# A change to a kernel

A Trainium2 kernel in raw Bass. Each change is traced through the code before it is run; then its result is given, and at the end why.

## The inputs

From the reference program:

~~~python
D_MODEL = 1024
BATCH = 1
SEQ = 256
DEPTH = 2
N_BRANCH = 5
BRANCH_W = D_MODEL // 4
HG_HEADS = 4
HG_DK = BRANCH_W // HG_HEADS
HG_CHUNK = 64
CONF_K = 31
SC_K = 3
AT_HEADS = 4
AT_KV_HEADS = 2
AT_HD = BRANCH_W // AT_HEADS
AT_BLOCK = 128
AT_WINDOW = 128
REL_BUCKETS = 32
REL_MAX_DIST = 128
MEM_LEN = 256
MEM_HEADS = 4
MEM_HD = BRANCH_W // MEM_HEADS
EPS = 1e-6
IN_COLS = (
    BRANCH_W, BRANCH_W, BRANCH_W, BRANCH_W, BRANCH_W,
    BRANCH_W, BRANCH_W, BRANCH_W,
    BRANCH_W, BRANCH_W, BRANCH_W, BRANCH_W,
    BRANCH_W, AT_KV_HEADS * AT_HD, AT_KV_HEADS * AT_HD, BRANCH_W,
    BRANCH_W, BRANCH_W,
)
IN_WIDTH = sum(IN_COLS)
F32 = jnp.float32
HEAD_DIM = 64
ROPE_THETA = 10000.0
Q_BLOCK = 128
LN_EPS = 1e-5
NSA_HEADS = 8
NSA_KV_HEADS = 2
NSA_GROUP = NSA_HEADS // NSA_KV_HEADS
CMP_BLOCK = 32
CMP_STRIDE = 16
CMP_HIDDEN = 2 * HEAD_DIM
SLC_BLOCK = 64
SLC_TOPN = 16
WINDOW = 512
FORCE_BONUS = 1.0e4
MOBA_HEADS = 8
MOBA_BLOCK = 256
MOBA_TOPK = 3
SB_HEADS = 16
def setup_inputs(seed=0):
    out = dict(first_inputs(seed))
    for name, value in second_inputs(seed + 1).items():
        if name != "x":
            out[name + "_2"] = value
    return out
def setup_inputs(seed=0):
    import zlib
    import numpy as np
    out = dict(_drawn_inputs(seed))
    spreads = {}
    factors = {'conf_ln_b': 4.198,
     'attn_sink': 50.099,
     'mem_norm': 4.721,
     'nsa_cmp_pos_k_2': 64.0,
     'nsa_cmp_pos_v_2': 42.163,
     'moe_b_grp_2': 21.747,
     'moe_b_rt_2': 25.899,
     'hg_lb_logits': 2.794,
     'conf_dw_b': 4.245,
     'conf_ln_g': 3.189,
     'hg_onorm': 2.695,
     'rel_bias': 3.022}
    for name, (base, spread) in spreads.items():
        noise = np.random.default_rng([zlib.crc32(name.encode()), seed]).standard_normal(out[name].shape)
        drawn = base * np.exp(spread * noise) if base else spread * noise
        out[name] = jnp.asarray(drawn.astype(out[name].dtype))
    for name, factor in factors.items():
        out[name] = (out[name] * factor).astype(out[name].dtype)
    return out
~~~

## The kernel

This version passes the check below. Parts that the changes do not touch are left out, as marked.

~~~python
import math
from contextlib import ExitStack
import numpy as np
import concourse.bass as bass
from concourse import mybir
F32 = mybir.dt.float32
F32R = mybir.dt.float32r
I32 = mybir.dt.int32
U32 = mybir.dt.uint32
ALU = mybir.AluOpType
ACT = mybir.ActivationFunctionType
AX_X = mybir.AxisListType.X
P = 128
# ... lines 14 to 17 left out
CW = 256
GSLOTS = 8
# ... lines 20 to 36 left out
def nth(seen, signal):
    seen[signal.name] = seen.get(signal.name, 0) + 1
    return seen[signal.name]
def build(nc, io, out_dram, stop=None):
    x_d, mem_d = io["x"], io["mem"]
    DEPTH, D = io["norm_pre"].shape
    S = x_d.shape[1]
    M = mem_d.shape[1]
    W = io["conf_ln_g"].shape[1]
# ... lines 46 to 49 left out
    T, KT, CT = S // P, D // P, W // P
    HD = 64
    HEADS = W // HD
    NCH = D // CW
# ... lines 54 to 57 left out
    with ctx:
        sb = lambda name, shape, dt=F32: ctx.enter_context(nc.sbuf_tensor(name, shape, dt))
# ... lines 60 to 64 left out
        memT = sb("memT", [P, KT, M])
        MT = sb("MT", [P, KT, S])
# ... lines 67 to 70 left out
        HV = sb("HV", [P, T, W])
# ... lines 72 to 81 left out
        meanW = sb("meanW", [P, P])
# ... lines 83 to 85 left out
        lbs = sb("lbs", [P, 4, 8])
# ... lines 87 to 92 left out
        E2 = work[:, 0:1024].rearrange("p (a n) -> p a n", a=2)
        SC = work[:, 1024:3072].rearrange("p (h q n) -> p h q n", h=HEADS, q=4)
        KL = [work[:, 3072:3584], proj[:, 10, :]]
        QL = [work[:, 3584:4096], proj[:, 11, :]]
        gates = big[:, :].rearrange("p (g n) -> p g n", g=GSLOTS)
        XM = work[:, 2048:4096].rearrange("p (t d) -> p t d", t=T)
        hq, kf, kb, af, ab, bx, convc, sbb, aq, mq = (proj[:, i, :] for i in range(10))
        akd, mk = gain[:, 1, 0:512], gain[:, 1, 512:1024]
# ... lines 101 to 112 left out
        banks = [ctx.enter_context(nc.psum_tensor(f"bank{i}", [P, 512], F32)) for i in range(8)]
# ... lines 114 to 171 left out
        consts_made, rstd_ready, normed, memL_ready, tanh_ready, fe_ready, lnf_ready = map(
            sem, ("consts_made", "rstd_ready", "normed", "memL_ready", "tanh_ready", "fe_ready", "lnf_ready"))
        level_diff, level_exp, level_ops, h_rstd, y_ready, conv_ready = map(
            sem, ("level_diff", "level_exp", "level_ops", "h_rstd", "y_ready", "conv_ready"))
# ... lines 176 to 178 left out
        cf_sq, cf_rstd, cf_n, cf_e, lb_exp, lb_in = map(
            sem, ("cf_sq", "cf_rstd", "cf_n", "cf_e", "lb_exp", "lb_in"))
# ... lines 181 to 190 left out
        ve_done, se_done, pool_done = map(sem, ("ve_done", "se_done", "pool_done"))
        uses = [0] * 8
        held = set()
        items = {}
        turn = [0]
        def open_bank(pe, key, hold=False):
            b = turn[0]
            while b in held:
                b = (b + 1) % 8
            turn[0] = (b + 1) % 8
            if uses[b]:
                pe.wait_ge(emptied[b], uses[b])
            uses[b] += 1
            items[key] = (b, uses[b])
            if hold:
                held.add(b)
            return banks[b]
        def fills(key):
            held.discard(items[key][0])
            splits_by[key] = len(splits)
            return filled[items[key][0]], 1
        def filled_at(key):
            return filled[items[key][0]], items[key][1]
        def empties(key):
            return emptied[items[key][0]], 1
        def emptied_at(key):
            return emptied[items[key][0]], items[key][1]
        def own(signal):
            made[signal.name] = made.get(signal.name, 0) + 1
            return made[signal.name]
# ... lines 221 to 242 left out
        for l in range(DEPTH):
            for name, n in (("npre", KT // CT), ("nmem", KT // CT), ("dw", CONF_K), ("dwb", 1), ("lng", 1), ("lnb", 1),
# ... lines 245 to 249 left out
        def pcol(name, j, r=0):
            return PC[:, j, PROWS[name] + r:PROWS[name] + r + 1]
        rel_d = nc.dram_tensor("rel_spread", (AT_HEADS, P, 512), F32, kind="Internal")
        block = ctx.enter_context(nc.Block())
# ... lines 254 to 261 stand in the diff
        GATE_SEQ = [(n, j) for n in ORDER for j in range(NCH)]
# ... lines 263 to 269 stand in the diff
        comb = rt[:, 0:2 * N_EXP].rearrange("p (t e) -> p t e", t=T)
        def out_key(i):
            kind, h = SOFT[i]
# ... lines 273 to 278 left out
        def _(eng):
            pe = {}
            mm = nc.tensor.matmul
# ... lines 282 to 284 left out
            def transposes(tag, src, first=None, second=None):
                open_ = [open_bank(eng, (tag, i), hold=True) for i in range(KT // 2)]
                for t in range(T):
                    if (first, second)[t] is not None:
                        eng.wait_ge((first, second)[t], nth(pe, (first, second)[t]))
                    for i in range(KT // 2):
# ... lines 291 to 293 left out
                        if t == T - 1:
                            last.then_inc(*fills((tag, i)))
                for i in range(KT // 2):
                    eng.wait_ge(*emptied_at((tag, i)))
            def columns(key, parts, token_major=False, width=CW):
# ... lines 299 to 311 left out
                last.then_inc(*fills(key))
            def memory_columns(key, parts, token_major):
# ... lines 314 to 320 left out
                last.then_inc(*fills(key))
# ... lines 322 to 327 left out
            last.then_inc(*fills("params"))
            for l in range(DEPTH):
                transposes(("hT", l), XN, half_normed, normed)
                def project(key):
                    w_in, w_kv, c0 = io["w_in"][l], io["w_mem_kv"][l], AKV * W
                    if key == "mk":
                        eng.wait_ge(memL_ready, nth(pe, memL_ready))
# ... lines 335 to 343 left out
                def gate(g):
                    n, j = GATE_SEQ[g]
                    columns(("gate", l, g), [rows8(io["w_gate"][l, n], j * CW, CW)])
                def level(i):
                    eng.wait_ge(level_ops, nth(pe, level_ops))
                    K_, Q_ = KL[i % 2], QL[i % 2]
                    for par in range(2):
# ... lines 351 to 362 left out
                        last.then_inc(*fills(("lev", l, i, par)))
                def att_qk(i):
                    kind, h = ("mem", i) if i < HEADS else ("win", i - HEADS)
                    if i == 0:
                        eng.wait_ge(*emptied_at(("mk", l)))
                        eng.wait_ge(*emptied_at(("mq", l)))
                    if i == HEADS:
                        eng.wait_ge(*emptied_at(("aq", l)))
                        eng.wait_ge(*emptied_at(("ak", l)))
# ... lines 372 to 376 left out
                    for t in range(T):
                        last = mm(ps[:, t * S:(t + 1) * S], q_[r0:r0 + HD, ct * S + t * P:ct * S + (t + 1) * P],
                                  k_[r0:r0 + HD, kt * S:(kt + 1) * S], start=True, stop=True)
                    last.then_inc(*fills(key))
                def att_transpose(i):
                    eng.wait_ge(probs_ready, nth(pe, probs_ready))
                    key = ("pt", l, i)
                    ps = open_bank(eng, key)
# ... lines 385 to 388 left out
                    last.then_inc(*fills(key))
                def att_pv(i):
                    h = i % HEADS
                    key = ("pv", l, i // HEADS)
                    ps = open_bank(eng, key, hold=True) if h == 0 else banks[items[key][0]]
                    if i == 0:
                        eng.wait_ge(*emptied_at(("mv", l)))
                    if i == HEADS:
                        eng.wait_ge(*emptied_at(("av", l)))
                    eng.wait_ge(*emptied_at(("pt", l, i)))
                    r0, ct = (h % 2) * HD, h // 2
                    for s in range(T):
                        v_ = MV[:, s, h * HD:(h + 1) * HD] if i < HEADS else \
                            AV[:, s, (h // 2) * HD:(h // 2 + 1) * HD]
                        last = mm(ps[r0:r0 + HD, ct * S:(ct + 1) * S], v_, PT[:, i % 2, s, :],
# ... lines 404 to 410 stand in the diff
                    transposes("memT", XM)
                for key in PRE:
                    project(key)
                for i in range(len(LEVELS)):
                    level(i)
                    for key in FILL[i]:
                        project(key)
                for par in range(2):
                    eng.wait_ge(*emptied_at(("lev", l, len(LEVELS) - 1, par)))
                eng.wait_ge(*emptied_at(("hi", l)))
                key = ("ho", l)
                ps = open_bank(eng, key)
                for h in range(HEADS):
                    r0, ct = (h % 2) * HD, h // 2
                    for s in range(T):
                        rhs = SC[:, head_slot(h), 1:4:2, :] if s == 0 else SC[:, head_slot(h), 0:3:2, :]
                        last = mm(ps[r0:r0 + HD, ct * S:(ct + 1) * S], HV[:, s, h * HD:(h + 1) * HD], rhs,
                                  start=s == 0, stop=s == T - 1)
                last.then_inc(*fills(key))
                if l == 0:
                    eng.wait_ge(rel_loaded, 32)
                    eng.wait_ge(consts_made, nth(pe, consts_made))
                    for h in range(AT_HEADS):
                        ps = open_bank(eng, ("rel", h))
                        mm(ps[:, :], relrow[0:REL_BUCKETS + 1, h:h + 1].to_broadcast([REL_BUCKETS + 1, P]), reltab,
                           start=True, stop=True).then_inc(*fills(("rel", h)))
                for i in range(ASTEPS):
                    if i < 2 * HEADS:
                        att_qk(i)
                    if i < GSLOTS:
                        gate(i)
                    if i == 1:
                        eng.wait_ge(*emptied_at(("ho", l)))
                        key = ("hms", l)
                        ps = open_bank(eng, key)
                        mm(ps[:, :], mean64, KL[0], start=True, stop=True).then_inc(*fills(key))
                    if 1 <= i < 2 * HEADS + 1:
# ... lines 448 to 459 stand in the diff
                        eng.wait_ge(*emptied_at(("pv", l, (BR_MEM, BR_AT).index(n))))
                    else:
                        eng.wait_ge(y_ready, nth(pe, y_ready))
                    b = l * NBR + g // NCH
                    eng.wait_ge(branch_loaded[b % 2], 16 * (b // 2 + 1))
                    wb = wb_slots[b % 2].rearrange("p (k n) -> p k n", k=CT)
                    for j in range(NCH):
                        key = ("br", l, g)
                        ps = open_bank(eng, key)
                        for m in range(2):
                            for k in range(CT):
                                last = mm(ps[:, m * S:(m + 1) * S], wb[:, k, (2 * j + m) * P:(2 * j + m + 1) * P],
                                          YT[:, n, k, :], start=k == 0, stop=k == CT - 1)
                        last.then_inc(*fills(key))
# ... lines 474 to 487 stand in the diff
                    columns(("out", l, j), [rows8(io["w_out"][l], j * CW, CW)], True)
            if stop == "block1":
# ... lines 490 to 496 left out
            def turned(i):
                eng.wait_ge(*emptied_at(("rope", i)))
                ps = open_bank(eng, ("rot", i))
                mm(ps[:, :], rot, raw[i % 2], start=True, stop=True).then_inc(*fills(("rot", i)))
# ... lines 501 to 510 left out
            def compress(c):
# ... lines 512 to 527 left out
                last.then_inc(*fills(("cmp", c)))
            def second_layer(c):
                eng.wait_ge(gelu_done, nth(pe, gelu_done))
                if c == 0:
                    ps = open_bank(eng, "kcc")
                    mm(ps[:, 0:KV * NC_], w2k, gk[:, 0:KV * NC_], start=True, stop=True).then_inc(*fills("kcc"))
                else:
# ... lines 535 to 537 left out
                    last.then_inc(*fills("vcc"))
# ... lines 539 to 552 left out
            for par in range(2):
# ... lines 554 to 561 left out
                last.then_inc(*fills(("cl", par)))
            def full_qk(i):
# ... lines 564 to 574 left out
                last.then_inc(*fills(("fq", i)))
# ... lines 576 to 750 left out
        def _(eng):
# ... lines 752 to 769 left out
            for l in range(DEPTH):
# ... lines 771 to 773 left out
                for b, n in enumerate(ORDER):
                    if b < 2:
                        eng.wait_ge(*filled_at(("ho", l)))
                    else:
                        eng.wait_ge(*filled_at(("br", l, NCH * (b - 1) - 1)))
# ... lines 779 to 805 left out
        def _(eng):
            ac = {}
# ... lines 808 to 813 left out
            def rms_stats(src, dst, n, signal, eps=0, at=0, halves_=(None, None)):
                q, ln, r = (small[:, at + 2 * i:at + 2 * i + 2] for i in range(3))
                for t in range(T):
                    if halves_[t] is not None:
                        eng.wait_ge(halves_[t], nth(ac, halves_[t]))
                    act(dst[:, t, :], src[:, t, :], ACT.Square, accum_out=q[:, t:t + 1]).then_inc(se_done, 1)
                    eng.wait_ge(se_done, own(se_done))
                act(ln, q, ACT.Ln, scale=1.0 / n, bias=cst[:, eps:eps + 1]).then_inc(se_done, 1)
                eng.wait_ge(se_done, own(se_done))
                act(r, ln, ACT.Exp, scale=-0.5).then_inc(signal, 1)
                eng.wait_ge(signal, own(signal))
            def copy_out(key, dst, width=512, scale=1.0, part=P):
                eng.wait_ge(*filled_at(key))
                ps = banks[items[key][0]]
                act(dst, ps[0:part, 0:width], ACT.Copy, scale=scale).then_inc(*empties(key))
            def tanh_out(key, dst, then):
                eng.wait_ge(*filled_at(key))
                ps = banks[items[key][0]]
                act(dst, ps[:, :], ACT.Tanh, scale=0.5).then_inc(then, 1)
                eng.wait_ge(then, own(then))
            def gained(tag, name, l):
                for i in range(KT // 2):
                    eng.wait_ge(*filled_at((tag, i)))
                    ps = banks[items[(tag, i)][0]]
                    for k in range(2):
                        kk = 2 * i + k
                        ins = act(hH[:, kk, :], ps[:, k * S:(k + 1) * S], ACT.Copy,
                                  scale=pcol((name, l), kk % CT, kk // CT))
# ... lines 842 to 845 left out
            eng.wait_ge(consts_made, nth(ac, consts_made))
            tiles = lambda a: a.rearrange("p (t a) s -> p t (a s)", t=T)
            for l in range(DEPTH):
                if l == 0:
                    eng.dma_start(XM, mem_d.rearrange("b (t p) d -> p (b t) d", p=P)).then_inc(m_loaded, 16)
                rms_stats(X, tiles(MT[:, :, :]), D, rstd_ready, halves_=(x_half, x_ready) if l else (None, None))
                if l == 0:
                    eng.wait_ge(*filled_at("params"))
                    ps = banks[items["params"][0]]
                    act(PC[:, :, 0:n_rows], ps[:, 0:CT * P].rearrange("p (j r) -> p j r", j=CT)[:, :, 0:n_rows],
                        ACT.Copy).then_inc(*empties("params"))
                    eng.wait_ge(*emptied_at("params"))
                    eng.wait_ge(m_loaded, 16)
# ... lines 859 to 865 stand in the diff
                    act(E2[:, d_, :], ps[:, :], ACT.Tanh, scale=0.5).then_inc(*empties((key, l)))
                if l == 0:
# ... lines 868 to 888 stand in the diff
                        n = dict(cz=BR_CF, sz=BR_SC, mz=BR_MEM, az=BR_AT, hz=BR_HG)[key]
                        tanh_out((key, l), flat3(YT[:, n]), tanh_ready)
                    elif key == "cb":
                        eng.wait_ge(*filled_at((key, l)))
                        ps = banks[items[(key, l)][0]]
                        act(convc, ps[:, :], ACT.Tanh, scale=0.5).then_inc(*empties((key, l)))
                    elif key == "av":
                        eng.wait_ge(*filled_at((key, l)))
                        ps = banks[items[(key, l)][0]]
                        act(AV[:, :, :], ps[:, :].rearrange("p (t n) -> p t n", t=T)[:, :, 0:2 * HD],
                            ACT.Copy).then_inc(*empties((key, l)))
                    elif key not in ("ca", "sv"):
                        dst = dict(sc=sct, sb=sbb, mq=mq, mk=mk, mv=flat3(MV[:, :, :]), aq=aq, ak=akd)[key]
                        copy_out((key, l), dst, scale=HD ** -0.5 if key in ("mq", "aq") else 1.0)
                def gate(g):
                    n = l * len(GATE_SEQ) + g
                    if n >= GSLOTS:
                        m = n - GSLOTS
                        eng.wait_ge(*emptied_at(("br", m // len(GATE_SEQ), m % len(GATE_SEQ))))
                    if n == 0:
                        eng.wait_ge(rel_stored, 16)
# ... lines 910 to 917 stand in the diff
                        act(E2[:, :, :], E2[:, :, :], ACT.Abs).then_inc(se_done, 1)
# ... lines 919 to 925 stand in the diff
                    projected(key)
                eng.wait_ge(*filled_at(("ho", l)))
                ps = banks[items[("ho", l)][0]]
                act(KL[1], ps[:, :], ACT.Copy).then_inc(se_done, 1)
                eng.wait_ge(se_done, own(se_done))
                act(KL[0], ps[:, :], ACT.Square).then_inc(*empties(("ho", l)))
                if l == 0:
                    for h in range(AT_HEADS):
                        copy_out(("rel", h), relwide[:, h, :])
                    eng.wait_ge(sink_loaded, 16)
                for i in range(ASTEPS):
                    if i < 2 * HEADS:
                        eng.wait_ge(max_ready, nth(ac, max_ready))
# ... lines 939 to 946 left out
                    if i < GSLOTS:
                        gate(i)
                    if i == 1:
# ... lines 950 to 952 left out
                        act(KL[0], ps[:, :], ACT.Ln, bias=cst[:, 0:1]).then_inc(*empties(("hms", l)))
                        eng.wait_ge(*emptied_at(("hms", l)))
                        act(KL[0], KL[0], ACT.Exp, scale=-0.5).then_inc(h_rstd, 1)
# ... lines 956 to 965 stand in the diff
                ps = banks[items[("cvar", l)][0]]
                act(QL[0][:, 0:S], ps[:, 0:S], ACT.Ln, bias=cst[:, 0:1]).then_inc(*empties(("cvar", l)))
                eng.wait_ge(*emptied_at(("cvar", l)))
                act(QL[0][:, 0:S], QL[0][:, 0:S], ACT.Exp, scale=-0.5).then_inc(cf_rstd, 1)
                eng.wait_ge(cf_rstd, own(cf_rstd))
# ... lines 971 to 977 stand in the diff
                scrap = flat2(PT[:, 0])
                for j in range(NCH):
# ... lines 980 to 984 left out
                for t in range(T):
                    act(scrap[:, 0:NCH], q8[:, t, :], ACT.Copy, accum_out=small[:, t:t + 1]).then_inc(se_done, 1)
                    eng.wait_ge(se_done, own(se_done))
                act(small[:, 2:4], small[:, 0:2], ACT.Ln, scale=1.0 / D, bias=cst[:, 0:1]).then_inc(se_done, 1)
                eng.wait_ge(se_done, own(se_done))
                act(rstd, small[:, 2:4], ACT.Exp, scale=-0.5).then_inc(rstd_ready, 1)
# ... lines 991 to 993 left out
            def ln_rsqrt():
                load_table(LN_EXP)
                eng.wait_ge(ln_var, nth(ac, ln_var))
                act(stat[:, 8:10], stat[:, 5:8:2], ACT.Ln, bias=cst[:, 2:3]).then_inc(se_done, 1)
                eng.wait_ge(se_done, own(se_done))
                act(stat[:, 10:12], stat[:, 8:10], ACT.Exp, scale=-0.5).then_inc(ln_rstd, 1)
                eng.wait_ge(ln_rstd, own(ln_rstd))
            def plain(tag):
                for i in range(KT // 2):
                    eng.wait_ge(*filled_at((tag, i)))
                    ps = banks[items[(tag, i)][0]]
                    act(flat2(hH[:, 2 * i:2 * i + 2, :]), ps[:, :], ACT.Copy).then_inc(high_ready, 1)
                    eng.wait_ge(high_ready, own(high_ready))
            eng.wait_ge(x_ready, nth(ac, x_ready))
            plain(("xT", 0))
            eng.wait_ge(pads_made, nth(ac, pads_made))
            eng.wait_ge(trig_arg, nth(ac, trig_arg))
            act(sin, ang, ACT.Sin).then_inc(se_done, 1)
            eng.wait_ge(se_done, own(se_done))
            act(cos, ang, ACT.Sin, scale=0.5).then_inc(trig_done, 1)
# ... lines 1014 to 1017 left out
            act(v2(VVc)[0:HD], v2(ps[:, :])[0:HD], ACT.Copy).then_inc(se_done, 1)
            eng.wait_ge(se_done, own(se_done))
            act(v2(VVc)[HD:P, :, 0:S - 1], v2(ps[:, :])[HD:P, :, 1:S], ACT.Copy).then_inc(*empties("vc"))
# ... lines 1021 to 1023 left out
            act(GA, ps[:, :].rearrange("p (t n) -> p t n", t=T)[:, :, 0:3 * NSA_H], ACT.Tanh, scale=0.5).then_inc(*empties("ga"))
            def compressed(c):
                eng.wait_ge(*filled_at(("cmp", c)))
                ps = banks[items[("cmp", c)][0]]
                act(cmpb[:, c:c + 1], ps[:, 32:33], ACT.Copy).then_inc(gelu_bias, 1)
                eng.wait_ge(gelu_bias, own(gelu_bias))
                eng.wait_ge(gelu_arg, nth(ac, gelu_arg))
                act(gt[:, 0:30], gt[:, 0:30], ACT.Tanh, scale=0.7978845608028654).then_inc(gelu_tanh, 1)
                eng.wait_ge(gelu_tanh, own(gelu_tanh))
            def spread_values():
# ... lines 1034 to 1041 left out
                ins.then_inc(*empties("vcc"))
            for i in range(9):
                if i >= 2:
                    eng.wait_ge(roped, nth(ac, roped))
# ... lines 1046 to 1052 left out
            for c in range(2):
                eng.wait_ge(*filled_at(("vm", c)))
                ps = banks[items[("vm", c)][0]]
                act(VM[:, :, c * CW:(c + 1) * CW], ps[:, :].rearrange("p (t n) -> p t n", t=T), ACT.Copy).then_inc(*empties(("vm", c)))
            def soft_exps(i):
                eng.wait_ge(max_ready, nth(ac, max_ready))
# ... lines 1059 to 1065 left out
                ins.then_inc(*empties(("fq", i)))
# ... lines 1067 to 1125 left out
            for i in range(SB_H + 3):
# ... lines 1127 to 1131 left out
                if i < SB_H:
# ... lines 1133 to 1138 left out
                    act(sp, sp, ACT.Ln, bias=cst[:, 1:2]).then_inc(sp_ln, 1)
# ... lines 1140 to 1146 left out
        def _(eng):
            ve = {}
            v = nc.vector
            tt, ts, stt = v.tensor_tensor, v.tensor_scalar, v.scalar_tensor_tensor
            def split_for(key, ahead=1):
                upto = min(len(splits), (splits_by[key] if key else 0) + ahead)
                for n in range(done_splits[0], upto):
                    _, _, _, width = chunks[splits[n]]
                    cut = lambda a: a.rearrange("p (k n) -> p k n", k=KT)[:, :, 0:width] if width < CW else a
                    raw_w, high, low = cut(ring[:, splits[n] % RING, :]), cut(wH[:, n % 2, :]), cut(wL[:, n % 2, :])
                    eng.wait_ge(*landed_at(splits[n]))
                    if n >= 2:
                        eng.wait_ge(*done_at(chunks[splits[n - 2]][1]))
                    v.tensor_copy(high, raw_w).then_inc(ve_done, 1)
                    eng.wait_ge(ve_done, own(ve_done))
                    tt(low, raw_w, high, ALU.subtract).then_inc(split_ready, 1)
                done_splits[0] = max(done_splits[0], upto)
            def low_parts(tag, name=None, l=0):
                for i in range(KT // 2):
# ... lines 1166 to 1174 left out
                    ins.then_inc(*empties((tag, i)))
            def split_tile(dst_h, dst_l, src, signal):
                v.tensor_copy(dst_h, src).then_inc(ve_done, 1)
                eng.wait_ge(ve_done, own(ve_done))
                tt(dst_l, src, dst_h, ALU.subtract).then_inc(signal, 1)
# ... lines 1180 to 1188 left out
            def sigmoid_of(e):
                ts(e, e, 0.5, 0.5, ALU.mult, ALU.add).then_inc(ve_done, 1)
                eng.wait_ge(ve_done, own(ve_done))
            def silu_bank(key, dst):
# ... lines 1193 to 1197 left out
                stt(dst, dst, 1.0, ps[:, :], ALU.add, ALU.mult).then_inc(*empties(key))
# ... lines 1199 to 1206 left out
            q4 = lambda i, l: lbs[:, i, 4 * l:4 * l + 4].rearrange("p (j d) -> p j d", j=CT)
            tt(q4(2, 0), lg[0], lg[1], ALU.max).then_inc(ve_done, 1)
            eng.wait_ge(ve_done, own(ve_done))
            tt(q4(0, 0), lg[0], q4(2, 0), ALU.subtract).then_inc(ve_done, 1)
            eng.wait_ge(ve_done, own(ve_done))
            tt(q4(0, 1), lg[1], q4(2, 0), ALU.subtract).then_inc(lb_in, 1)
            eng.wait_ge(lb_in, own(lb_in))
            split_for(("hb", 0))
# ... lines 1215 to 1223 left out
            tt(q4(1, 0), q4(0, 0), q4(0, 0), ALU.subtract).then_inc(ve_done, 1)
            eng.wait_ge(ve_done, own(ve_done))
            tt(q4(1, 1), q4(0, 0), q4(0, 1), ALU.add).then_inc(ve_done, 1)
            eng.wait_ge(ve_done, own(ve_done))
            tt(q4(1, 1), q4(1, 1), q4(0, 0), ALU.subtract).then_inc(ve_done, 1)
# ... lines 1229 to 1234 stand in the diff
            normalise(XM, XM, mrstd, (None, m_normed))
            eng.wait_ge(early_loaded, 16)
            for l in range(DEPTH):
                if l:
                    eng.wait_ge(rstd_ready, nth(ve, rstd_ready))
                    normalise(X, XN, rstd, (half_normed, normed))
                    low_parts(("hT", l), "npre", l)
                for d_, (key, k_, a_) in enumerate((("hf", kf, af), ("hb", kb, ab))):
# ... lines 1243 to 1256 stand in the diff
                        s = slice(j * S, (j + 1) * S)
                        v.tensor_tensor_scan(a_[:, s], ones_row, E2[:, d_, s], 0.0, ALU.mult, ALU.add)\
                            .then_inc(ve_done, 1)
                        eng.wait_ge(ve_done, own(ve_done))
                tt(bx, ab, E2[:, 1, :], ALU.subtract).then_inc(ve_done, 1)
                eng.wait_ge(ve_done, own(ve_done))
# ... lines 1263 to 1270 stand in the diff
                        split_for((key, l))
                        eng.wait_ge(*emptied_at((key, l)))
                        sigmoid_of(convc)
                    elif key == "ca":
                        split_for((key, l))
                        eng.wait_ge(*filled_at((key, l)))
                        ps = banks[items[(key, l)][0]]
                        tt(convs[:, :, CONF_K // 2:CONF_K // 2 + S], tiles3(ps[:, :]), tiles3(convc),
                           ALU.mult).then_inc(*empties((key, l)))
                        split_for((key, l))
                        eng.wait_ge(*emptied_at((key, l)))
                    elif key == "sv":
                        split_for(("sc", l))
                        eng.wait_ge(*emptied_at(("sc", l)))
                        split_for((key, l))
                        eng.wait_ge(*filled_at((key, l)))
                        ps = banks[items[(key, l)][0]]
                        tt(scw[:, :, 1:1 + S], tiles3(ps[:, :]), tiles3(sct), ALU.mult).then_inc(*empties((key, l)))
                        split_for((key, l))
                        eng.wait_ge(*emptied_at((key, l)))
                    elif key in ("cz", "sz", "mz", "az", "hz"):
                        n = dict(cz=BR_CF, sz=BR_SC, mz=BR_MEM, az=BR_AT, hz=BR_HG)[key]
                        silu_bank((key, l), flat(YT[:, n]))
                    if key == "sz":
                        for j in range(CT):
                            y = sct[:, j * S:(j + 1) * S]
                            ts(y, scw[:, j, 0:S], pcol(("scw", l), j, 0), None, ALU.mult).then_inc(ve_done, 1)
                            eng.wait_ge(ve_done, own(ve_done))
                            for k in range(1, SC_K):
                                stt(y, scw[:, j, k:k + S], pcol(("scw", l), j, k), y, ALU.mult, ALU.add)\
                                    .then_inc(ve_done, 1)
                                eng.wait_ge(ve_done, own(ve_done))
                        split_for(("sb", l))
                        eng.wait_ge(*emptied_at(("sb", l)))
                        stt(sct, sct, 0.5, sbb, ALU.mult, ALU.mult).then_inc(ve_done, 1)
                        eng.wait_ge(ve_done, own(ve_done))
                        y = flat(YT[:, BR_SC])
                        split_for(("sz", l))
                        eng.wait_ge(*emptied_at(("sz", l)))
                        tt(y, y, sct, ALU.mult).then_inc(y_ready, 1)
                        eng.wait_ge(y_ready, own(y_ready))
                def taps(step):
                    for j, k in TAPS[step * PER_STEP:(step + 1) * PER_STEP]:
                        c = convc[:, j * S:(j + 1) * S]
                        u = convs[:, j, k:k + S]
                        w = pcol(("dw", l), j, k)
                        if k == 0:
                            ins = ts(c, u, w, pcol(("dwb", l), j), ALU.mult, ALU.add)
                        else:
                            ins = stt(c, u, w, c, ALU.mult, ALU.add)
                        done = conv_ready if (j, k) == TAPS[-1] else ve_done
                        ins.then_inc(done, 1)
                        eng.wait_ge(done, own(done))
                def level_prepare(i):
                    h = LEVELS[i]
                    K_, Q_ = KL[i % 2], QL[i % 2]
                    if h == 0:
                        v.tensor_copy(Q_, hq).then_inc(ve_done, 1)
# ... lines 1329 to 1345 left out
                    lo, hi = slice(0, h), slice(h, 2 * h)
# ... lines 1347 to 1349 left out
                    tt(blk(K_)[:, :, hi], blk(kb)[:, :, hi], e1[:, :, hi], ALU.mult).then_inc(ve_done, 1)
                    eng.wait_ge(ve_done, own(ve_done))
                    tt(blk(Q_)[:, :, hi], blk(hq)[:, :, hi], e0[:, :, hi], ALU.mult).then_inc(ve_done, 1)
                    eng.wait_ge(ve_done, own(ve_done))
                    tt(blk(Q_)[:, :, lo], blk(hq)[:, :, lo], e1[:, :, lo], ALU.mult).then_inc(level_ops, 1)
                    eng.wait_ge(level_ops, own(level_ops))
                def level_scores(i):
                    h = LEVELS[i]
                    for par in range(2):
# ... lines 1359 to 1371 left out
                        ins.then_inc(*empties(("lev", l, i, par)))
                        split_for(("lev", l, i, par))
                        eng.wait_ge(*emptied_at(("lev", l, i, par)))
                def softmax_front(i):
# ... lines 1376 to 1382 left out
                    if i < HEADS:
                        v.tensor_copy(flat(Lx), ps[:, :]).then_inc(*empties(("qk", l, i)))
                    else:
                        tt(Lx, ps[:, :].rearrange("p (t n) -> p t n", t=T), relb[:, i - HEADS], ALU.add).then_inc(*empties(("qk", l, i)))
# ... lines 1387 to 1390 left out
                    if i >= HEADS:
                        k = l * AT_HEADS + i - HEADS
                        ts(mx[:, 0:T], mx[:, 0:T], sinkb[:, k:k + 1], None, ALU.max).then_inc(ve_done, 1)
                        eng.wait_ge(ve_done, own(ve_done))
                    ts(negm[:, 0:T], mx[:, 0:T], -1.0, None, ALU.mult).then_inc(max_ready, 1)
                    eng.wait_ge(max_ready, own(max_ready))
                def softmax_back(i):
                    split_for(("gate", l, min(i, GSLOTS - 1)))
# ... lines 1399 to 1404 left out
                    for t in range(T):
                        ins = ts(L[:, i % 2, t, :], L[:, i % 2, t, :], rden[:, t:t + 1], None, ALU.mult)
                    ins.then_inc(probs_ready, 1)
                    eng.wait_ge(probs_ready, own(probs_ready))
                for i in range(len(LEVELS)):
                    level_prepare(i)
                    if i == 0:
# ... lines 1412 to 1418 stand in the diff
                level_scores(len(LEVELS) - 1)
                for key in FILL[len(LEVELS) - 1]:
                    projected(key)
                for i in range(ASTEPS):
                    if i < 2 * HEADS:
                        if l == 0 and i == HEADS:
# ... lines 1425 to 1431 stand in the diff
                        split_for(("gate", l, 1))
                        eng.wait_ge(h_rstd, nth(ve, h_rstd))
                        stt(KL[1], KL[1], pcol(("onorm", l), 0), KL[0], ALU.mult, ALU.mult).then_inc(ve_done, 1)
# ... lines 1435 to 1438 left out
                    if i in (HEADS + 1, 2 * HEADS + 1):
                        a = i // HEADS - 1
                        y = flat(YT[:, (BR_MEM, BR_AT)[a]])
                        split_for(("pv", l, a))
                        eng.wait_ge(*filled_at(("pv", l, a)))
                        ps = banks[items[("pv", l, a)][0]]
# ... lines 1445 to 1458 stand in the diff
                    tt(cc, cc, QL[0][:, 0:S].unsqueeze(1).to_broadcast([P, CT, S]), ALU.mult).then_inc(ve_done, 1)
                    eng.wait_ge(ve_done, own(ve_done))
                    for j in range(CT):
                        ins = ts(convc[:, j * S:(j + 1) * S], convc[:, j * S:(j + 1) * S], pcol(("lng", l), j),
                                 pcol(("lnb", l), j), ALU.mult, ALU.add)
# ... lines 1464 to 1466 left out
                    stt(QL[0], QL[0], 1.0, convc, ALU.add, ALU.mult).then_inc(ve_done, 1)
                    eng.wait_ge(ve_done, own(ve_done))
                    y = flat(YT[:, BR_CF])
                    stt(y, QL[0], 0.25, y, ALU.mult, ALU.mult).then_inc(y_ready, 1)
# ... lines 1471 to 1477 stand in the diff
                    split_for(("br", l, g))
                    eng.wait_ge(*filled_at(("br", l, g)))
                    ps = banks[items[("br", l, g)][0]]
                    gs = gates[:, (l * len(GATE_SEQ) + g) % GSLOTS, :]
                    dst = flat(MT[:, 2 * j:2 * j + 2, :])
                    first = n == ORDER[0]
                    stt(dst if first else tmp, gs, 1.0, ps[:, :], ALU.add, ALU.mult).then_inc(*empties(("br", l, g)))
# ... lines 1485 to 1489 left out
                    if n == ORDER[-1]:
                        split_tile(flat(hH[:, 2 * j:2 * j + 2, :]), flat(hL[:, 2 * j:2 * j + 2, :]), dst, merged)
                for j in range(NCH):
# ... lines 1493 to 1495 left out
                    ts(XN[:, :, j * CW:(j + 1) * CW], ps[:, :].rearrange("p (t n) -> p t n", t=T),
                                0.5, None, ALU.mult).then_inc(*empties(("out", l, j)))
# ... lines 1498 to 1509 left out
            def layer_norm(sources, n):
                for key, t0, t1, c0, c1 in sources:
# ... lines 1512 to 1516 left out
                    stt(b, a, ALPHA, src, ALU.mult, ALU.add).then_inc(*empties(key))
# ... lines 1518 to 1532 left out
                for t in range(T):
                    stt(XN[:, t, :], XN[:, t, :], stat[:, 4 + 2 * t:5 + 2 * t], gain[:, 0, :],
                        ALU.subtract, ALU.mult).then_inc(ve_done, 1)
# ... lines 1536 to 1547 left out
            ts(ang, ang, invf, None, ALU.mult).then_inc(ve_done, 1)
            eng.wait_ge(ve_done, own(ve_done))
            ts(angn, ang, 1.0 / (2 * math.pi), 12582912.0, ALU.mult, ALU.add).then_inc(ve_done, 1)
            eng.wait_ge(ve_done, own(ve_done))
            ts(angn, angn, -12582912.0, None, ALU.add).then_inc(ve_done, 1)
# ... lines 1553 to 1559 left out
            ts(ang, ang, 3.1415925, -3.1415925, ALU.min, ALU.max).then_inc(trig_arg, 1)
# ... lines 1561 to 1564 left out
            ts(cos, cos, -2.0, 1.0, ALU.mult, ALU.add).then_inc(ve_done, 1)
# ... lines 1566 to 1845 left out
    for b, lo, hi in t5_segments(N_BUCKETS, P):
# ... lines 1847 to 1856 left out
def packed(inputs):
    arrays = {name: np.ascontiguousarray(inputs[name]) for name in _INS}
    D, W = arrays["x"].shape[2], arrays["conf_ln_g"].shape[1]
# ... lines 1860 to 1874 left out
    HD, S, n_exp = arrays["hg_onorm"].shape[1], arrays["x"].shape[1], arrays["moe_w_gate_2"].shape[1]
# ... lines 1876 to 1890 left out
~~~

## The check

Each version is built for the chip and then run in the instruction-level simulator with its race detector on. The run must end, and the outputs must be finite and agree with the reference within bounds. A version can fail by a data race, a semaphore race, a deadlock, NaN or inf, wrong values, a read of memory that it has not written, or a refusal by the build. The simulator fills memory that was never written with NaN and refuses most reads of bytes that still belong to an earlier tile. The race detector takes semaphore waits and drains, with what follows from them, as order. Queue order serves between TensorE's matmuls and transposes, except in the row-tile case below; on another engine it does not order a compute instruction's write after an earlier compute instruction's read, whatever the distance. It also counts as data races, when nothing orders them, two engines on one PSUM bank and 32-partition quadrant, reads included; two matmuls from different row tiles of one tiling mode into one bank and quadrant; and two Pool instructions in which different Q7 cores both read or both write the same 16 partitions, the cores being counted from each operand's start partition. A wait on an engine's compute instruction covers its earlier compute instructions. Most reads of SBUF or PSUM bytes last written under another tensor's name are refused, padding included.

## Change 1, to the kernel above

~~~diff
--- before.py
+++ after.py
@@ -254,8 +254,8 @@
         AKV = 13
         BR_HG, BR_CF, BR_SC, BR_AT, BR_MEM = range(5)
         ORDER = (BR_SC, BR_HG, BR_MEM, BR_AT, BR_CF)
-        PRE = ("cb", "ca")
-        FILL = (("cz", "sc"), ("sv", "sb"), ("sz", "mq"), ("mk", "mv"), ("mz", "aq"), ("ak",), ("av",), ("az",),
+        PRE = ("cb", "ca", "cz")
+        FILL = (("sc",), ("sv", "sb"), ("sz", "mq"), ("mk", "mv"), ("mz", "aq"), ("ak",), ("av",), ("az",),
                 ("hz",))
         COL = dict(hq=0, hf=1, hb=2, hi=3, hz=4, ca=5, cb=6, cz=7, sb=8, sc=9, sv=10, sz=11, aq=12, az=14, mq=15,
                    mz=16)
@@ -263,7 +263,8 @@
         LEVELS = [128, 64, 32, 16, 8, 4, 2, 1, 0]
         ASTEPS = 2 * HEADS + 2
         TAPS = [(j, k) for j in range(CT) for k in range(CONF_K)]
-        PER_STEP = -(-len(TAPS) // (len(LEVELS) - 1 + ASTEPS - 1))
+        PER_STEP = 4
+        MEAN_AT, VAR_AT, CONF_AT = 6, 9, 11
         head_slot = lambda h: h // 2 + 2 * (h % 2)
         SOFT = [(kind, 2 * a + b) for a in range(NSA_H // 2) for b in range(2) for kind in ("slc", "win")]
         SOFT += [("moba", h) for h in range(MOBA_H)]
@@ -404,7 +405,7 @@
                                   start=s == 0, stop=s == T - 1)
                     if h == HEADS - 1:
                         last.then_inc(*fills(key))
-                for key in ("hq", "hf", "hb", "hi"):
+                for key in ("hf", "hb", "hq", "hi"):
                     project(key)
                 if l == 0:
                     eng.wait_ge(m_normed, nth(pe, m_normed))
@@ -448,12 +449,6 @@
                         att_transpose(i - 1)
                     if 2 <= i < 2 * HEADS + 2:
                         att_pv(i - 2)
-                eng.wait_ge(conv_ready, nth(pe, conv_ready))
-                key = ("cmean", l)
-                ps = open_bank(eng, key)
-                for j in range(CT):
-                    last = mm(ps[:, 0:S], meanW[:, :], convc[:, j * S:(j + 1) * S], start=j == 0, stop=j == CT - 1)
-                last.then_inc(*fills(key))
                 g = 0
                 for n in ORDER:
                     if n in (BR_MEM, BR_AT):
@@ -474,14 +469,21 @@
                         g += 1
                         if g + GSLOTS - 1 < len(GATE_SEQ):
                             gate(g + GSLOTS - 1)
-                    if n == ORDER[0]:
-                        eng.wait_ge(cf_sq, nth(pe, cf_sq))
-                        key = ("cvar", l)
-                        ps = open_bank(eng, key)
-                        for j in range(CT):
-                            last = mm(ps[:, 0:S], meanW[:, :], QL[0][:, j * S:(j + 1) * S], start=j == 0,
-                                      stop=j == CT - 1)
-                        last.then_inc(*fills(key))
+                        if g == MEAN_AT:
+                            eng.wait_ge(conv_ready, nth(pe, conv_ready))
+                            key = ("cmean", l)
+                            ps = open_bank(eng, key)
+                            for j in range(CT):
+                                last = mm(ps[:, 0:S], meanW[:, :], convc[:, j * S:(j + 1) * S], start=j == 0, stop=j == CT - 1)
+                            last.then_inc(*fills(key))
+                        if g == VAR_AT:
+                            eng.wait_ge(cf_sq, nth(pe, cf_sq))
+                            key = ("cvar", l)
+                            ps = open_bank(eng, key)
+                            for j in range(CT):
+                                last = mm(ps[:, 0:S], meanW[:, :], QL[0][:, j * S:(j + 1) * S], start=j == 0,
+                                          stop=j == CT - 1)
+                            last.then_inc(*fills(key))
                 for j in range(NCH):
                     eng.wait_ge(merged, nth(pe, merged))
                 for j in range(NCH):
@@ -859,7 +861,6 @@
                     rms_stats(XM, tiles(MT[:, :, :]), D, m_rstd, 0, 6)
                 load_table(EXP_TANH)
                 gained(("hT", l), "npre", l)
-                copy_out(("hq", l), hq)
                 for d_, key in enumerate(("hf", "hb")):
                     eng.wait_ge(*filled_at((key, l)))
                     ps = banks[items[(key, l)][0]]
@@ -868,21 +869,11 @@
                     eng.wait_ge(lb_in, nth(ac, lb_in))
                     act(lbs[:, 1, :], lbs[:, 0, :], ACT.Exp).then_inc(lb_exp, 1)
                     eng.wait_ge(lb_exp, own(lb_exp))
-                copy_out(("hi", l), HV[:, :, :].rearrange("p t n -> p (t n)"))
-                if l == 0:
-                    for i in range(KT // 2):
-                        copy_out(("memT", i), memT[:, 2 * i:2 * i + 2, :].rearrange("p k s -> p (k s)"))
                 for d_, a_ in enumerate((af, ab)):
                     eng.wait_ge(fe_ready, nth(ac, fe_ready))
                     act(E2[:, d_, :], E2[:, d_, :], ACT.Ln).then_inc(lnf_ready, 1)
                     eng.wait_ge(lnf_ready, own(lnf_ready))
-                if l == 0:
-                    for i in range(KT // 2):
-                        eng.wait_ge(*emptied_at(("memT", i)))
-                for k in range(KT):
-                    ins = act(MT[:, k, :], memT[:, k, :], ACT.Copy, scale=pcol(("nmem", l), k % CT, k // CT))
-                ins.then_inc(memL_ready, 1)
-                eng.wait_ge(memL_ready, own(memL_ready))
+                copy_out(("hq", l), hq)
                 flat3 = lambda a: a.rearrange("p t n -> p (t n)")
                 def projected(key):
                     if key in ("cz", "sz", "mz", "az", "hz"):
@@ -910,8 +901,6 @@
                     eng.wait_ge(*filled_at(("gate", l, g)))
                     ps = banks[items[("gate", l, g)][0]]
                     act(gates[:, n % GSLOTS, :], ps[:, :], ACT.Tanh, scale=0.5).then_inc(*empties(("gate", l, g)))
-                for key in PRE:
-                    projected(key)
                 for i in range(len(LEVELS)):
                     if LEVELS[i]:
                         eng.wait_ge(level_diff, nth(ac, level_diff))
@@ -919,7 +908,19 @@
                         eng.wait_ge(se_done, own(se_done))
                         act(E2[:, :, :], E2[:, :, :], ACT.Exp, scale=-1.0).then_inc(level_exp, 1)
                         eng.wait_ge(level_exp, own(level_exp))
-                    if i:
+                    if i == 0:
+                        copy_out(("hi", l), HV[:, :, :].rearrange("p t n -> p (t n)"))
+                        if l == 0:
+                            for i in range(KT // 2):
+                                copy_out(("memT", i), memT[:, 2 * i:2 * i + 2, :].rearrange("p k s -> p (k s)"))
+                                eng.wait_ge(*emptied_at(("memT", i)))
+                        for k in range(KT):
+                            ins = act(MT[:, k, :], memT[:, k, :], ACT.Copy, scale=pcol(("nmem", l), k % CT, k // CT))
+                        ins.then_inc(memL_ready, 1)
+                        eng.wait_ge(memL_ready, own(memL_ready))
+                        for key in PRE:
+                            projected(key)
+                    else:
                         for key in FILL[i - 1]:
                             projected(key)
                 for key in FILL[len(LEVELS) - 1]:
@@ -956,10 +957,12 @@
                         eng.wait_ge(h_rstd, own(h_rstd))
                     if 1 <= i < 2 * HEADS + 1:
                         copy_out(("pt", l, i - 1), PT[:, (i - 1) % 2].rearrange("p s n -> p (s n)"))
+                for g in range(GSLOTS, GSLOTS + MEAN_AT):
+                    gate(g)
                 eng.wait_ge(*emptied_at(("cmean", l)))
                 act(QL[0], convc, ACT.Square).then_inc(cf_sq, 1)
                 eng.wait_ge(cf_sq, own(cf_sq))
-                for g in range(GSLOTS, GSLOTS + NCH):
+                for g in range(GSLOTS + MEAN_AT, GSLOTS + VAR_AT):
                     gate(g)
                 load_table(LN_EXP)
                 eng.wait_ge(*filled_at(("cvar", l)))
@@ -971,7 +974,7 @@
                 eng.wait_ge(cf_n, nth(ac, cf_n))
                 act(QL[0], convc, ACT.Tanh, scale=0.5).then_inc(cf_e, 1)
                 eng.wait_ge(cf_e, own(cf_e))
-                for g in range(GSLOTS + NCH, len(GATE_SEQ)):
+                for g in range(GSLOTS + VAR_AT, len(GATE_SEQ)):
                     gate(g)
                 load_table(LN_EXP)
                 q8 = stat[:, 0:T * NCH].rearrange("p (t j) -> p t j", t=T)
@@ -1229,6 +1232,10 @@
             eng.wait_ge(ve_done, own(ve_done))
             ts(lbs[:, 2, :], lbs[:, 1, :], -1.0, 1.0, ALU.mult, ALU.add).then_inc(ve_done, 1)
             eng.wait_ge(ve_done, own(ve_done))
+            ts(lbs[:, 2, :], lbs[:, 2, :], 0.5, None, ALU.mult).then_inc(ve_done, 1)
+            eng.wait_ge(ve_done, own(ve_done))
+            tt(lbs[:, 1, :], lbs[:, 1, :], lbs[:, 2, :], ALU.add).then_inc(ve_done, 1)
+            eng.wait_ge(ve_done, own(ve_done))
             LB = lambda i, l, j, d_: lbs[:, i, 4 * l + 2 * j + d_:4 * l + 2 * j + d_ + 1]
             eng.wait_ge(m_loaded, 16)
             eng.wait_ge(m_rstd, nth(ve, m_rstd))
@@ -1243,14 +1250,12 @@
                     e = E2[:, d_, :]
                     split_for((key, l))
                     eng.wait_ge(*emptied_at((key, l)))
-                    sigmoid_of(e)
                     for j in range(CT):
                         ts(e[:, j * S:(j + 1) * S], e[:, j * S:(j + 1) * S], LB(2, l, j, d_), LB(1, l, j, d_),
                            ALU.mult, ALU.add).then_inc(ve_done, 1)
                         eng.wait_ge(ve_done, own(ve_done))
                     ts(k_, e, -1.0, 1.0, ALU.mult, ALU.add).then_inc(fe_ready, 1)
                     eng.wait_ge(fe_ready, own(fe_ready))
-                split_for(("hi", l))
                 for d_, a_ in enumerate((af, ab)):
                     eng.wait_ge(lnf_ready, nth(ve, lnf_ready))
                     for j in range(CT):
@@ -1263,8 +1268,9 @@
                 split_for(("hq", l))
                 eng.wait_ge(*emptied_at(("hq", l)))
                 if l == 0:
+                    split_for(("hi", l))
                     for i in range(KT // 2):
-                        eng.wait_ge(*emptied_at(("memT", i)))
+                        eng.wait_ge(*filled_at(("memT", i)))
                 tiles3 = lambda a: a.rearrange("p (c n) -> p c n", c=CT)
                 def projected(key):
                     if key == "cb":
@@ -1412,7 +1418,6 @@
                         for key in PRE:
                             projected(key)
                     else:
-                        taps(i - 1)
                         level_scores(i - 1)
                         for key in FILL[i - 1]:
                             projected(key)
@@ -1425,7 +1430,7 @@
                             eng.wait_ge(bias_loaded, 16 * T)
                             eng.wait_ge(sink_loaded, 16)
                         softmax_front(i)
-                    taps(len(LEVELS) - 1 + i)
+                    taps(i)
                     if i < 2 * HEADS:
                         softmax_back(i)
                     if i == 2:
@@ -1445,14 +1450,15 @@
                         stt(y, y, 0.5, ps[:, :], ALU.mult, ALU.mult).then_inc(*empties(("pv", l, a)))
                         split_for(("pv", l, a))
                         eng.wait_ge(*emptied_at(("pv", l, a)))
-                split_for(("cmean", l))
-                eng.wait_ge(*filled_at(("cmean", l)))
-                ps = banks[items[("cmean", l)][0]]
                 cc = tiles3(convc)
-                tt(cc, cc, ps[:, 0:S].unsqueeze(1).to_broadcast([P, CT, S]), ALU.subtract)\
-                    .then_inc(*empties(("cmean", l)))
-                split_for(("cmean", l))
-                eng.wait_ge(*emptied_at(("cmean", l)))
+                def conformer_centre():
+                    split_for(("cmean", l))
+                    eng.wait_ge(*filled_at(("cmean", l)))
+                    ps = banks[items[("cmean", l)][0]]
+                    tt(cc, cc, ps[:, 0:S].unsqueeze(1).to_broadcast([P, CT, S]), ALU.subtract)\
+                        .then_inc(*empties(("cmean", l)))
+                    split_for(("cmean", l))
+                    eng.wait_ge(*emptied_at(("cmean", l)))
                 def conformer_end():
                     split_for(("cvar", l))
                     eng.wait_ge(cf_rstd, nth(ve, cf_rstd))
@@ -1471,7 +1477,11 @@
                     eng.wait_ge(y_ready, own(y_ready))
                 tmp = flat(L[:, 0])
                 for g, (n, j) in enumerate(GATE_SEQ):
-                    if g == NCH:
+                    if ASTEPS + g < -(-len(TAPS) // PER_STEP):
+                        taps(ASTEPS + g)
+                    if g == MEAN_AT + 1:
+                        conformer_centre()
+                    if g == CONF_AT:
                         conformer_end()
                     split_for(("gate", l, g))
                     eng.wait_ge(*emptied_at(("gate", l, g)))
~~~

### Trace

1. Hunks in order.
   - PRE gains "cz" and FILL[0] loses it.
   - PER_STEP becomes 4, with MEAN_AT 6, VAR_AT 9, CONF_AT 11.
   - PE projects hf, hb, hq, hi.
   - PE's cmean and cvar matmuls move inside the inner `for j` loop of the branch loop.
   - ScalarE copies hq after the two Ln activations. It moves hi, memT, MT scaling and PRE behind level 0's Exp.
   - ScalarE gates regroup as 8..13, 14..16, 17..19.
   - VectorE folds the sigmoid's halves into `lbs` and drops `sigmoid_of(e)` and `split_for(("hi", l))`. For l == 0 it waits on filled, not emptied, memT.
   - Taps leave the level loop and run in attention and branch steps. The centre step becomes a function called at g == 7, and the end step is called at g == 11.

2. Arithmetic of `lbs`. Before: s = 0.5t + 0.5, then f = B·s + A with B = 1 - A. Now B' = 0.5B and A' = A + B', so f = B'·t + A' is the same value. For l = 0, A = 0, so both forms give 0.5t + 0.5. For l = 1, A comes from exponentials normalised in part on hidden lines, and an ulp-sized shift is small beside it. Each new op is followed by `eng.wait_ge(ve_done, own(ve_done))`, so the in-place reads are ordered. `e` is read after the wait on `emptied_at((key, l))`, hence after Tanh's completion.

3. First splits. `split_for(("hb", 0))` now covers 2 + 1 = 3 splits: hf, hb, hq. Split n = 2 waits for hf's matmuls, which need split 0 and hT only. ScalarE's lb_exp comes after hb's Tanh, and hb's split is done, so VectorE's later lb_exp wait can end.
   Does dropping `split_for(("hi", l))` starve hi? `split_for(("hq", l))` reaches splits_by = 3 plus one ahead, which is hi, and waits for its chunk to land and for hb done. At l = 1 the same offset holds. cb is then split by `projected("cb")`, or at l = 0 by the new `split_for(("hi", l))`.

4. Opening banks at l = 0: params 0, hT 1-4, hf 5, hb 6, hq 7, hi 0, memT 1-4, cb 5, ca 6, cz 7, lev0 0 and 1. PE ends `transposes("memT", XM)` with waits on emptied memT. Could that close a cycle?
   ScalarE empties memT only after level_diff, which needs VectorE to pass `eng.wait_ge(*filled_at(("memT", i)))`. The fills precede PE's emptied waits, so VectorE proceeds to level_prepare(0). ScalarE does Abs and Exp, then copies hi and memT, and PE resumes. Before the fills PE needs only hi's split and m_normed; both are issued by VectorE earlier. Under the old emptied wait there would be a cycle, and the changed line removes it.

5. Is filled enough for memory? XM is work[2048:4096]; VectorE next writes E2, KL[0], QL[0] and later SC in the same tensor. Each memT fill is on that bank's last transpose at t == T-1, so waiting for all of them covers every XM read. memT itself is a separate buffer, written and read by ScalarE with `eng.wait_ge(*emptied_at(("memT", i)))` between. The inner loop reuses the name `i`, but nothing later in that iteration reads it and the outer iterator resets it.
   MT: memL_ready still precedes PE's mk read. hq: VectorE waits emptied hq before level_prepare reads it. HV is read at ho, where PE waits emptied hi.

6. E2 hand-over. ScalarE's Ln outputs are read by VectorE's scans and by `tt(bx, ab, E2[:, 1, :], ...)`, each waited. VectorE then writes the level difference, and ScalarE waits level_diff. Delayed hi and PRE copies touch no E2.

7. cz in PRE. VectorE takes cb, ca, cz after level_prepare(0); ScalarE takes the same three after level 0's Exp. tanh_ready is raised in the same sequence: cz, sz, mz, az, hz. PE then opens lev0 in banks 0 (hi emptied) and 1 (memT emptied). sc's split is reached at the latest by `split_for(("lev", l, 0, par))`: seven splits plus one is sc. sv follows at the latest at lev1 and sz at lev2, so no split is missing. At l = 1 cb's split waits hq done and ca's waits hi done; both are already fed.

8. Taps. There are CT·CONF_K = 62 taps, so ceil(62/4) = 16 steps. Attention gives steps 0..9, and branches g = 0..5 give 10..15. Step 15 slices TAPS[60:64], which contains TAPS[-1], so conv_ready rises once, at g = 5. g = 6 fails 16 < 16. Each tap waits on its own semaphore.

9. PE at g == MEAN_AT. After br 5 and gate 13, g is 6 and PE waits conv_ready. VectorE runs taps(15) before waiting for br 5, so the signal arrives. gate 13's split comes from `split_for(("br", l, 5))` with one ahead, also before that block. The inner `for j in range(CT)` shadows j, but j is not used again before the outer loop resets it.
   VectorE's g = 6 needs br 6, which PE issues after cmean. At g = 7 `conformer_centre` waits filled cmean and empties it.

10. ScalarE: gates 8..13 need br 0..5 emptied, all satisfied by VectorE through g = 5. Then emptied cmean, Square, cf_sq. Gates 14..16 need br 6..8. PE's cvar stands after gate 16 and waits cf_sq, already possible. Order agrees on both sides: 13, cmean, 14, 15, 16, cvar.
   Bank rotation: br5, g13, cmean, br6, g14, br7, g15, br8, g16, cvar, br9, g17, br10, g18, br11, g19, br12. Taking br5 as 0, g17 (11) reuses br6 (3), g18 (13) br7, br11 (14) g15, br12 (16) g16, and the following opening cvar. None waits on g17, which ScalarE empties only after cf_n.

11. VectorE at g = 11 calls `conformer_end`, which waits cf_rstd. ScalarE gets there with filled cvar, reached after gate 16, hence br 8 emptied at g = 8. cf_n then releases Tanh, cf_e, and gates 17..19. VectorE first needs gate 17 at g = 17, so no cycle. y_ready is raised for SC, HG, CF, and PE's third wait is before g = 16.

12. Longer lifetimes. convc is read by PE (cmean) before the centre write: filled cmean orders it. Square reads convc after emptied cmean, and the next convc write follows cf_rstd. QL[0] is written by Square, read by cvar, rewritten after filled cvar. Branch weights in wb_slots were already loaded from `filled_at(("ho", l))`, while the taps and QL[0] were live, and later loads reuse those slots. The placement of wb_slots and convs is left out. Printed aliases show no other writer of convc or QL[0] in this phase; tmp is L[:, 0].

13. Weighing. No cycle, unordered pair or changed value emerged. The riskiest new access is VectorE's overwrite of XM's bytes after the weaker memT wait; it is closed by `eng.wait_ge(*filled_at(("memT", i)))`, placed on the last transpose of each bank. What remains is hidden placement and hidden waits. The forecast is a pass.

Verdict before the run: it passes the check (chance of passing: 87 in 100).

### Result

The version passed the check.

## Why change 1 passed

A near version deadlocked:

~~~text
DeadlockException: Deadlock detected!
simulate(): machine quiescent with 11 timeline(s) still parked — deadlock:
  Core 0: DVE waits for ACT, ACT waits for PE, PE waits for DVE.
  Core 0: DVE is stuck at I-13712 (TensorTensor, kernel.py:1352): level_exp (Sem136) is 0 and must be >= 1. ACT I-12380 (Activation, kernel.py:920) would add 1, but comes 4 instructions after I-12373, where ACT is stuck; 15 more instructions would add to it.
  Core 0: ACT is stuck at I-12373 (Activation, kernel.py:894): bank5_filled (Sem105) is 1 and must be >= 2. PE I-349 (Matmult, kernel.py:311) would add 1, but comes 48 instructions after I-301, where PE is stuck; 57 more instructions would add to it.
[cut]
~~~

From that version to this one (the hunks that bear on the fault; one other is left out):

~~~diff
--- before.py
+++ after.py
@@ -911,6 +902,4 @@
                     ps = banks[items[("gate", l, g)][0]]
                     act(gates[:, n % GSLOTS, :], ps[:, :], ACT.Tanh, scale=0.5).then_inc(*empties(("gate", l, g)))
-                for key in PRE:
-                    projected(key)
                 for i in range(len(LEVELS)):
                     if LEVELS[i]:
@@ -920,5 +909,17 @@
                         act(E2[:, :, :], E2[:, :, :], ACT.Exp, scale=-1.0).then_inc(level_exp, 1)
                         eng.wait_ge(level_exp, own(level_exp))
-                    if i:
+                    if i == 0:
+                        copy_out(("hi", l), HV[:, :, :].rearrange("p t n -> p (t n)"))
+                        if l == 0:
+                            for i in range(KT // 2):
+                                copy_out(("memT", i), memT[:, 2 * i:2 * i + 2, :].rearrange("p k s -> p (k s)"))
+                                eng.wait_ge(*emptied_at(("memT", i)))
+                        for k in range(KT):
+                            ins = act(MT[:, k, :], memT[:, k, :], ACT.Copy, scale=pcol(("nmem", l), k % CT, k // CT))
+                        ins.then_inc(memL_ready, 1)
+                        eng.wait_ge(memL_ready, own(memL_ready))
+                        for key in PRE:
+                            projected(key)
+                    else:
                         for key in FILL[i - 1]:
                             projected(key)
@@ -1268,6 +1269,7 @@
                 eng.wait_ge(*emptied_at(("hq", l)))
                 if l == 0:
+                    split_for(("hi", l))
                     for i in range(KT // 2):
-                        eng.wait_ge(*emptied_at(("memT", i)))
+                        eng.wait_ge(*filled_at(("memT", i)))
                 tiles3 = lambda a: a.rearrange("p (c n) -> p c n", c=CT)
                 def projected(key):
~~~

The easiest break is ScalarE's order around level 0. VectorE calls `level_prepare(0)`, which needs `level_exp`, before `projected("cb")`, which supplies later weight splits. ScalarE must therefore raise `level_exp` before it waits for a PRE bank whose split comes only after `level_prepare(0)`. Now `.then_inc(level_exp, 1)` stands before `for key in PRE:`.

The near version ran ScalarE's PRE loop before the levels loop. Its message shows the ring. DVE waits for `level_exp`, which is 0. The activation that would add 1 comes 4 instructions after ACT's stop at `bank5_filled` >= 2. By recount, bank 5 holds hf and then cb, so this is cb's fill. PE waits for DVE, likely for cb's split, since near `split_for(("hq", l))` reached only hi.

The added `split_for(("hi", l))` reaches cb at layer 0 only. Alone it would not suffice: ca's split would still stand behind `level_prepare(0)` (not run). At layer 1 only the ScalarE order protects.

Moving the memT copies behind Exp would make a second ring if VectorE still waited for them to be emptied; `eng.wait_ge(*filled_at(("memT", i)))` prevents it (not run). The deciding rule comes from the code's waits and the message: an engine's queue stops at an unmet wait.

The trace in hindsight. The forecast was right. Steps 4 and 7 carry it. Step 4 closes the memT ring. Step 7 has the fact behind the near deadlock, "ScalarE takes the same three after level 0's Exp", but never asks what the opposite order does, so that risk is closed only in part.

Step 1 says that VectorE drops `split_for(("hi", l))` and leaves out that the change adds it again for l == 0; step 3 names that line.

The counts hold: 62 taps, 16 steps, the last slice 60:64, cb in bank 5, seven splits plus one giving sc, gate 17 after br 9.

Steps 2 and 12 lean on left-out lines (`lbs` normalisation, placement of wb_slots and convs). The pass settles both for the checker, not for the chip.

To carry over. When copies or bank reads move around a cross-engine handshake, list per engine the signal it raises and the fills it waits for, and check that each signal stands before any wait whose fill needs the receiver's later work. Do this for each layer, since a prefetch may cover only the first.
